# A change to a kernel

A Trainium2 kernel in raw Bass. Each change is traced through the code before it is run; then its result is given, and at the end why.

## The inputs

From the reference program:

~~~python
D_MODEL = 1024
BATCH = 1
SEQ = 1024
DEPTH = 2
CHUNK = 64
Q_BLOCK = 128
HEAD_DIM = 64
EPS = 1e-5
NEG = -1e30
A_HEADS = 4
A_V_DIM = 2 * HEAD_DIM
B_HEADS = 4
B_KV_HEADS = 2
B_GROUP = B_HEADS // B_KV_HEADS
B_WINDOW = 128
B_WIN_CHUNKS = B_WINDOW // CHUNK
C_HEADS = 4
N_ALIBI = A_HEADS + B_HEADS
D_MIX = A_HEADS * A_V_DIM + B_HEADS * HEAD_DIM + C_HEADS * HEAD_DIM
D_FF = 4 * D_MODEL
SPLIT_SIZES = (
    A_HEADS * 2 * HEAD_DIM,
    A_HEADS * 2 * HEAD_DIM,
    A_HEADS * A_V_DIM,
    B_HEADS * HEAD_DIM,
    B_KV_HEADS * HEAD_DIM,
    B_KV_HEADS * HEAD_DIM,
    C_HEADS * HEAD_DIM,
    C_HEADS * HEAD_DIM,
    C_HEADS * HEAD_DIM,
    C_HEADS,
)
D_IN = sum(SPLIT_SIZES)
kernel_name = "hybrid_diff_swa_sink_fox_block"
_drawn_inputs = setup_inputs
def setup_inputs(seed: int = 0) -> dict:
    key = jax.random.key(seed)
    ks = jax.random.split(key, 13)
    nrm = jax.random.normal
    f32 = jnp.float32
    x = nrm(ks[0], (BATCH, SEQ, D_MODEL), f32)
    w_in = nrm(ks[1], (DEPTH, D_MODEL, D_IN), f32) * D_MODEL ** -0.5
    a_lambda = 0.1 * nrm(ks[2], (DEPTH, 4, HEAD_DIM), f32)
    a_subln = 1.0 + 0.02 * nrm(ks[3], (DEPTH, A_V_DIM), f32)
    b_sinks = 0.5 * nrm(ks[4], (DEPTH, B_HEADS), f32)
    c_fbias = 3.0 + 0.5 * nrm(ks[5], (DEPTH, C_HEADS), f32)
    w_out = nrm(ks[6], (DEPTH, D_MIX, D_MODEL), f32) * D_MIX ** -0.5
    g_mix = 1.0 + 0.02 * nrm(ks[7], (DEPTH, D_MODEL), f32)
    g_mlp = 1.0 + 0.02 * nrm(ks[8], (DEPTH, D_MODEL), f32)
    w_up = nrm(ks[9], (DEPTH, D_MODEL, D_FF), f32) * D_MODEL ** -0.5
    w_down = nrm(ks[10], (DEPTH, D_FF, D_MODEL), f32) * D_FF ** -0.5
    g_final = 1.0 + 0.02 * nrm(ks[11], (D_MODEL,), f32)
    return {"x": x, "w_in": w_in, "a_lambda": a_lambda, "a_subln": a_subln, "b_sinks": b_sinks,
            "c_fbias": c_fbias, "w_out": w_out, "g_mix": g_mix, "g_mlp": g_mlp,
            "w_up": w_up, "w_down": w_down, "g_final": g_final}
def setup_inputs(seed=0):
    import zlib
    import numpy as np
    out = dict(_drawn_inputs(seed))
    spreads = {}
    factors = {'a_subln': 4.618, 'b_sinks': 37.517, 'g_final': 23.147, 'c_fbias': 22.976, 'g_mlp': 4.792}
    for name, (base, spread) in spreads.items():
        noise = np.random.default_rng([zlib.crc32(name.encode()), seed]).standard_normal(out[name].shape)
        drawn = base * np.exp(spread * noise) if base else spread * noise
        out[name] = __import__('jax').numpy.asarray(drawn.astype(out[name].dtype))
    for name, factor in factors.items():
        out[name] = (out[name] * factor).astype(out[name].dtype)
    return out
~~~

## The kernel

This version passes the check below. Parts that the changes do not touch are left out, as marked.

~~~python
import math
from contextlib import ExitStack
import numpy as np
import concourse.bass as bass
from concourse import mybir
F32 = mybir.dt.float32
F32R = mybir.dt.float32r
ALU = mybir.AluOpType
ACT = mybir.ActivationFunctionType
AX = mybir.AxisListType
P = 128
BANK = 512
KB = 1024
class Half:
    def __init__(self, index, step, units, slab=None, side=0):
        self.index, self.step, self.units, self.slab, self.side = index, step, units, slab, side
        self.blocks = sum(n for _, _, n in units)
        self.last = False
# ... lines 19 to 22 left out
        self.step, self.first, self.half = step, first, half
        self.values = None
        self.pieces, self.ends, self.ended, self.split = [], None, None, []
        self.turns_v = None
# ... lines 27 to 30 left out
def hybrid_encoder(nc, x, w_in, a_lambda, a_subln, b_sinks, c_fbias, w_out, g_mix, g_mlp,
                   w_up, w_down, g_final, out):
    _, S, D = x.shape
    DEPTH = w_in.shape[0]
    HD = a_lambda.shape[2]
# ... lines 36 to 40 left out
    NC = D // P
    NQ = S // P
# ... lines 43 to 46 left out
    OFF_BQ = OFF_AV + AH * 2 * HD
# ... lines 48 to 56 left out
    ORDER = [("B", 0), ("B", 1), ("C", 0), ("C", 1), ("A", 0), ("A", 1), ("A", 2), ("A", 3)]
    PAIRS = len(ORDER)
    FIRST_A = 4
# ... lines 60 to 63 left out
    Q, K, V_ = 0, 1, 2
    SLABS = [None, (0, Q), (0, K), (0, V_), (1, Q), (2, K), (2, Q), (2, V_)]
# ... lines 66 to 77 stand in the diff
    EVACS = IN + NPARTIAL + 8 + GROUPS * 2 * NC
    FFN_LOAD, FFN_DONE, FFN_EVAC = IN + 9, IN + 8, IN + NPARTIAL + 8
    NSPLIT = IN - 1
    NTURNS = sum(1 for s in SLABS if s and s[1] == V_)
    def slab_of(p, kind):
        return SLABS.index((0 if ORDER[p][0] == "B" and kind != Q else p, kind))
# ... lines 84 to 89 left out
    NT = PAIRS * NQ
# ... lines 91 to 93 left out
        return i + 1 - blocks, blocks
    def phases(t):
# ... lines 96 to 106 stand in the diff
        halves.append(Half(len(halves), step, units, slab, side))
        return halves[-1]
    for t in range(NT + 1):
        mine = []
        if t:
            grp, b = ORDER[(t - 1) // NQ][0], window(t - 1)[1]
            if grp == "A":
                mine = [add_half(t - 1, [(0, at, min(4, b - at))]) for at in range(0, b, 4)]
            elif 2 * b <= 4:
                mine = [add_half(t - 1, [(0, 0, b), (1, 0, b)])]
            else:
                mine = [add_half(t - 1, [(j, at, min(4, b - at))]) for j in range(2) for at in range(0, b, 4)]
            mine[-1].last = True
        for slab in MIX_AT.get(t, []):
            mine += [add_half(None, [(0, 4 * side, 4)], slab, side) for side in range(2)]
        for k, half in enumerate(mine or [None]):
# ... lines 123 to 128 left out
    for h in halves:
        if h.slab is None:
            h.used = used
            used += 1
            same = [o.used + 1 for o in halves[:h.index] if o.slab is None and (o.index - h.index) % 2 == 0]
            h.frees = same[-1] if same else 0
# ... lines 135 to 185 stand in the diff
        for j in range(2):
            at = (j + 2 if len(now) >= 4 else j) if wide else 0
            now[min(at, len(now) - 1)].exps.append(j)
        now[1 if wide and len(now) >= 4 else 0].second = wide
    def load_done(n):
        return n if n < EXTRA else n - 1
# ... lines 192 to 196 left out
    with ExitStack() as ctx:
        def sem(name):
            return ctx.enter_context(nc.semaphore(name))
        base = (nc.sbuf_base + 31) // 32 * 32
        def place(name, shape, offset, dtype=F32):
            return nc.alloc_sbuf_tensor_at(name, shape, dtype, offset=base + offset)
        W_AT, REGION_AT, PT_AT = 0, (20 * KB, 84 * KB), 148 * KB
        TMP_AT, RMS_AT, GATE_AT, X_AT, T_AT = 156 * KB, 160 * KB, 164 * KB, 168 * KB, 200 * KB
# ... lines 205 to 215 left out
        first_rows = place("first_rows", [P, NQ, D], REGION_AT[1])
# ... lines 217 to 223 left out
        causal_raw = place("causal_raw", [P, P], PT_AT)
        lam_raw = place("lam_raw", [P, DEPTH * 4 * HD], PT_AT + 4 * KB)
        lam_prod_place = place("lam_prod", [P, DEPTH * 2 * HD], PT_AT + 6 * KB)
        sq_sum = place("sq_sum", [P, S], TMP_AT)
        part = place("part", [P, S], TMP_AT)
# ... lines 229 to 236 stand in the diff
        def small(name, shape, dtype=F32):
            t = place(name, shape, cursor[0], dtype)
# ... lines 239 to 246 stand in the diff
        causal = small("causal", [P, P], F32R)
        NPAR = (2 * DEPTH + 1) * NC
        param = small("param", [P, 64])
        mix_gain = small("mix_gain", [P, DEPTH * NC])
        q_scale = small("q_scale", [P, PAIRS])
# ... lines 252 to 258 left out
        rms_col = small("rms_col", [P, NQ])
# ... lines 260 to 263 left out
        row_sum = small("row_sum", [P, 8])
        sink_exp = small("sink_exp", [P, 8])
        inv_sum = small("inv_sum", [P, 8])
        lam_ratio = small("lam_ratio", [P, 8])
        a_sum = small("a_sum", [P, AH * NQ])
# ... lines 269 to 274 stand in the diff
        w_hi_done = sem("w_hi_done")
        w_split = sem("w_split")
        slab_done = sem("slab_done")
# ... lines 278 to 313 left out
        o_summed = sem("o_summed")
        o_normed = sem("o_normed")
        o_squared = sem("o_squared")
# ... lines 317 to 322 left out
        setup_pool = sem("setup_pool")
        setup_dve = sem("setup_dve")
        setup_act = sem("setup_act")
        setup_pe = sem("setup_pe")
# ... lines 327 to 332 left out
        def w_slot(l, done):
            return (DONE * l + done) % 2
# ... lines 335 to 339 left out
        def _(sp):
# ... lines 341 to 358 left out
            for l in range(DEPTH):
                win = w_dram(w_in, l)
                def load_proj(s):
                    if s == 0:
                        return load(l, s, halves_of(win[:, :, D_IN - P:D_IN]))
                    p, kind = SLABS[s]
                    grp, n = ORDER[p]
                    if grp == "B" and kind == Q:
                        at = OFF_BQ + HD * n
# ... lines 368 to 373 left out
                if l == 0:
                    sp.dma_start(lam_raw[:], a_lambda.rearrange("(o l) k d -> o (l k d)", o=1).to_broadcast([P, DEPTH * 4 * HD])).then_inc(bc_loaded, 16)
                    sp.dma_start(sink_raw[:], b_sinks.rearrange("(o l) h -> o (l h)", o=1).to_broadcast([P, DEPTH * BH])).then_inc(bc_loaded, 16)
# ... lines 377 to 382 left out
                def load_out(k):
                    load(l, OUT + k if k < 4 else OUT + k + 1, halves_of(wo[:, :, k * P:(k + 1) * P]))
# ... lines 385 to 387 left out
                for k in range(3):
                    load_out(k)
                for c in range(LATE):
                    restore(c)
                load_out(3)
# ... lines 393 to 403 stand in the diff
                    with sp.Fori(0, NC // 2) as m:
                        for j in range(2):
# ... lines 406 to 412 left out
                sp.dma_start(out_rows[:, :, i * w:(i + 1) * w], rows[:, :, i * w:(i + 1) * w]).then_inc(out_done, 16)
            sp.wait_ge(out_done, 4 * 16)
# ... lines 415 to 428 stand in the diff
            def norm_squares(n):
                for k in range(NC):
                    pool.wait_ge(squared, NC * n + k + 1)
                    if k == 0:
                        if n:
                            pool.wait_ge(ss_done, n)
                        nc.gpsimd.tensor_tensor(sq_sum[:], ring[0][:], ones[:, 0:1].to_broadcast([P, S]),
                                                ALU.mult).then_inc(sq_added, 1)
                    else:
                        pool.wait_ge(sq_added, NC * n + k)
                        nc.gpsimd.tensor_tensor(sq_sum[:], sq_sum[:], ring[k % 2][:], ALU.add).then_inc(sq_added, 1)
# ... lines 440 to 446 stand in the diff
                    o = o_out[:, FIRST_A + n].rearrange("p (b e) -> p b e", e=P)
                    nc.gpsimd.tensor_tensor(o, o, o_inv[:, n * NQ:(n + 1) * NQ].unsqueeze(2).to_broadcast([P, NQ, P]),
                                            ALU.mult).then_inc(o_scaled, 1)
                for n in range(2, IN):
# ... lines 451 to 453 left out
                for n in range(OUT, OUT + 3):
                    low_weights(n)
                scale_head(2)
                low_weights(OUT + 3)
                pool.wait_ge(w_hi_done, LOADS * l + EXTRA + 1)
# ... lines 459 to 464 stand in the diff
        def _(act):
            A = nc.scalar
            def split_load(l, n):
                act.wait_ge(w_loaded, 32 * LOADS * l + 32 * n + 32)
                if n == EXTRA:
                    A.activation(xw_hi[:].rearrange("p i k n -> p (i k) n"), w_raw[:, 0:2 * NPARTIAL],
                                 ACT.Copy).then_inc(w_hi_done, 1)
                    return
                d = load_done(n)
                if DONE * l + d > 1:
                    act.wait_ge(slab_done, DONE * l + d - 1)
                A.activation(w_hi[:, w_slot(l, d)], w_raw[:], ACT.Copy).then_inc(w_hi_done, 1)
            def prepare(n, k, c, h_hi, gain, square=True):
                if square:
                    if NC * n + k >= 2:
                        act.wait_ge(sq_added, NC * n + k - 1)
                    A.activation(ring[k % 2][:], xt[:, c], ACT.Square).then_inc(squared, 1)
# ... lines 482 to 510 left out
            for l in range(DEPTH):
                here, there = l % 2, (l + 1) % 2
                q_hi, k_hi, v_parts, probs = q_his[there], k_his[there], v_partss[there], probss[there]
                def part_high(s):
                    p, kind = SLABS[s]
                    if kind == V_:
                        act.wait_ge(v_turned, NTURNS * l + sum(1 for z in SLABS[1:s + 1] if z[1] == V_))
                        A.activation(v_parts[:, kv_slot(p), :, 0], ps[1][:].rearrange("p (b d) -> p b d", d=P),
                                     ACT.Copy).then_inc(part_hi, 1)
                        return
                    act.wait_ge(evacuated, EVACS * l + s + 1)
                    dst = q_hi[:, q_slot(p)] if kind == Q else k_hi[:, kv_slot(p)]
                    A.activation(dst, part[:], ACT.Copy).then_inc(part_hi, 1)
# ... lines 524 to 547 left out
                def exponentials(t, j):
                    p, i = t // NQ, t % NQ
                    grp, n = ORDER[p]
                    width, at = window(t)[1] * P, (2 * t + j) % 8
                    act.wait_ge(max_done, NT * l + t + 1)
                    total = a_sum[:, n * NQ + i:n * NQ + i + 1] if grp == "A" and j == 0 else row_sum[:, at:at + 1]
# ... lines 554 to 560 left out
                def half_high(half):
                    act.wait_ge(turned, NHALF * l + half.index + 1)
                    bank = bank_of(l, half)
                    src = ps[2][:, BANK * bank:BANK * bank + half.blocks * P]
                    if half.slab is not None:
                        c = chunk_of(half.slab)
                        A.activation(wide_hi[here][:, half.slab, at_slab(half)], src, ACT.Copy,
                                     scale=mix_gain[:, NC * l + c:NC * l + c + 1]).then_inc(pt_hi_done, 1)
                        return
                    if NUSED * l + half.frees:
                        act.wait_ge(pt_used, NUSED * l + half.frees)
                    A.activation(pt_hi[:, bank, 0:half.blocks], src.rearrange("p (b q) -> p b q", q=P),
                                 ACT.Copy).then_inc(pt_hi_done, 1)
                def finish_o(t):
                    p, i = t // NQ, t % NQ
                    grp, n = ORDER[p]
                    act.wait_ge(o_summed, NT * l + t + 1)
                    if grp == "A":
                        if NQ * (AH * l + n) + i:
                            act.wait_ge(o_squared, NQ * (AH * l + n) + i)
                        A.activation(o_junk[:], o_out[:, p, i * P:(i + 1) * P], ACT.Square,
                                     accum_out=o_sq[:, n * NQ + i:n * NQ + i + 1]).then_inc(o_squared, 1)
                        return
                    act.wait_ge(inv_ready, NQ * FIRST_A * l + t + 1)
                    for j in range(2):
                        at = i * P + (HD * n if grp == "B" else HD * j)
                        o = o_out[:, j if grp == "B" else p, at:at + HD]
                        e = A.activation(o, o, ACT.Copy, scale=inv_sum[:, (2 * t + j) % 8:(2 * t + j) % 8 + 1])
                    e.then_inc(o_normed, 1)
                def rms_of_heads(n0, n1):
# ... lines 591 to 611 stand in the diff
                    half_high(half)
                h_hi = wide_hi[there]
# ... lines 614 to 620 stand in the diff
                u_hi = wide_hi[here]
                def next_weights(k, j):
                    act.wait_ge(w_loaded, 32 * (LOADS * l + FFN_LOAD + 2) + 32 * k + 32)
                    act.wait_ge(slab_done, DONE * l + FFN_DONE + 1 + k)
                    A.activation(w_hi[:, w_slot(l, FFN_DONE + j)], w_raw[:], ACT.Copy).then_inc(w_hi_done, 1)
# ... lines 626 to 666 left out
        def _(dve):
# ... lines 668 to 676 left out
            dve.wait_ge(setup_pool, 5)
# ... lines 678 to 682 left out
            V.memset(near[:, 0:CHUNK], NEG)
            V.memset(near[CHUNK:P, CHUNK:P], NEG)
# ... lines 685 to 691 stand in the diff
                dve.wait_ge(w_hi_done, LOADS * l + n + 1)
                j = w_slot(l, load_done(n))
                V.tensor_tensor(w_lo[:, j], w_raw[:], w_hi[:, j].bitcast(F32), ALU.subtract).then_inc(w_split, 1)
# ... lines 695 to 698 left out
            def invert_rms(n):
                dve.wait_ge(rms_done, n + 1)
                V.reciprocal(rms_col[:], rms_col[:]).then_inc(rms_inverted, 1)
            for c in range(NC):
                dve.wait_ge(x_turned, c + 1)
                V.tensor_copy(xt[:, c], ps[2 + c % 2][:]).then_inc(x_ready, 1)
# ... lines 705 to 709 left out
            for l in range(DEPTH):
# ... lines 711 to 713 left out
                def evacuate(s):
# ... lines 715 to 717 left out
                    p, kind = SLABS[s]
                    src = ps[s % 2 if s < 4 else 1]
# ... lines 720 to 725 left out
                def part_low(s):
                    p, kind = SLABS[s]
                    dve.wait_ge(part_hi, NSPLIT * l + s)
                    if kind == V_:
                        e = V.tensor_tensor(v_parts[:, kv_slot(p), :, 1], ps[1][:].rearrange("p (b d) -> p b d", d=P),
                                            v_parts[:, kv_slot(p), :, 0].bitcast(F32), ALU.subtract)
                    elif kind == Q:
                        e = V.tensor_tensor(q_lo[:, q_slot(p)], part[:], q_hi[:, q_slot(p)].bitcast(F32), ALU.subtract)
                    else:
                        e = V.tensor_tensor(k_lo[:, kv_slot(p)], part[:], k_hi[:, kv_slot(p)].bitcast(F32), ALU.subtract)
                    e.then_inc(split_done, 1)
# ... lines 737 to 855 left out
                def sum_values(t):
# ... lines 857 to 868 left out
                    else:
                        dst = o_out[:, p, i * P:(i + 1) * P].rearrange("p (m e) -> p m e", e=HD)
# ... lines 871 to 882 left out
                def add_out(k):
                    dve.wait_ge(x_back[k], 16 * (l + 1))
                    dve.wait_ge(slab_done, DONE * l + OUT + k + 1)
                    V.tensor_tensor(xt[:, k], ps[1][:], xt[:, k], ALU.add).then_inc(evacuated, 1)
                dve.wait_ge(x_spilled, 16 * NC * (l + 1))
                for s in slots:
# ... lines 889 to 893 left out
                    if s.first and t:
                        if ORDER[(t - 1) // NQ][0] == "A":
                            combine(t - 1)
                        else:
# ... lines 898 to 904 stand in the diff
                            evacuate(s.ends)
                        else:
# ... lines 907 to 912 stand in the diff
                        lambdas()
                    if t in SCALE_AT and s.first:
# ... lines 915 to 921 stand in the diff
                V.drain()
                o = o_out[:, PAIRS - 1].rearrange("p (b e) -> p b e", e=P)
                V.tensor_tensor(o, o, o_inv[:, 3 * NQ:4 * NQ].unsqueeze(2).to_broadcast([P, NQ, P]),
# ... lines 925 to 929 left out
                for f, c in enumerate(OFIN):
                    dve.wait_ge(x_back[c], 16 * (l + 1))
                    if c < NPARTIAL:
                        lasts += 1
                        dve.wait_ge(last_done, NPARTIAL * l + lasts)
                    else:
# ... lines 936 to 942 stand in the diff
                u_hi, u_lo = wide_hi[here], wide_lo[here]
                def next_weights(k, j):
                    dve.wait_ge(w_hi_done, LOADS * l + FFN_LOAD + 3 + k)
                    z = w_slot(l, FFN_DONE + j)
                    V.tensor_tensor(w_lo[:, z], w_raw[:], w_hi[:, z].bitcast(F32), ALU.subtract).then_inc(w_split, 1)
                def hidden(g, m, j):
                    dve.wait_ge(slab_done, DONE * l + FFN_DONE + 16 * g + 2 * m + (j + 1))
# ... lines 950 to 969 left out
                for k in range(NC):
                    dve.wait_ge(slab_done, DONE * l + FFN_DONE + 16 * (GROUPS - 1) + NC + k + 1)
                    V.tensor_tensor(xt[:, k], ps[k % 2][:], xt[:, k], ALU.add).then_inc(evacuated, 1)
# ... lines 973 to 980 left out
            for c in range(NC):
                dve.wait_ge(y_turned, c + 1)
                V.tensor_tensor(rows[:, :, c * P:(c + 1) * P], ps[FINAL_PS[c % 3]][:].rearrange("p (b d) -> p b d", d=P),
                                rms_col[:].unsqueeze(2).to_broadcast([P, NQ, P]), ALU.mult).then_inc(rows_done, 1)
        @block.tensor
        def _(pe):
# ... lines 987 to 993 stand in the diff
                for b in range(NQ):
                    mm = T.matmul(ps[2][:, b:b + 1], sq_sum[:, b * P:(b + 1) * P], ones[:], start=True, stop=True)
                mm.then_inc(ss_done, 1)
# ... lines 997 to 1003 stand in the diff
                for n, (w, h) in enumerate(((w0, h0), (w0, h1), (w1, h0))):
                    for t in range(S // BANK):
                        mm = T.matmul(ps[p][:, bass.ts(t, BANK)], w, h[:, bass.ts(t, BANK)],
                                      start=(start and n == 0), stop=(stop and n == 2))
# ... lines 1008 to 1021 stand in the diff
                h_hi, h_lo = wide_hi[here], wide_lo[here]
                q_hi, q_lo, k_hi, k_lo = q_his[there], q_los[there], k_his[there], k_los[there]
                v_parts, probs = v_partss[there], probss[there]
                def piece(s, c, p):
                    j = w_slot(l, s)
                    mm = accumulate(p, w_hi[:, j, c], w_lo[:, j, c], h_hi[:, c], h_lo[:, c], c == 0, c == NC - 1)
                    if c == NC - 1:
                        mm.then_inc(slab_done, 1)
                def project(s):
                    pe.wait_ge(w_split, LOADS * l + s + 1)
# ... lines 1032 to 1085 left out
                def dense(pieces):
                    for s, c in pieces:
# ... lines 1088 to 1105 left out
                        mm = accumulate(1, w_hi[:, j, chunk_of(c)], w_lo[:, j, chunk_of(c)], wide_hi[here][:, c],
                                        wide_lo[here][:, c], c == 0, c == LATE - 1)
                        if c == LATE - 1:
                            mm.then_inc(slab_done, 1)
                def turn_half(half):
# ... lines 1111 to 1113 left out
                    if half.slab is not None:
                        if half.slab < FIRST_A:
                            pe.wait_ge(o_normed, NQ * FIRST_A * l + NQ * (half.slab + 1 if half.slab >= 2 else 2))
                        else:
                            pe.wait_ge(o_scaled, AH * l + half.slab - FIRST_A + 1)
                        src = o_out[:, half.slab]
                    elif ORDER[half.step // NQ][0] == "A":
                        pe.wait_ge(combined, NQ * AH * l + half.step - NQ * FIRST_A + 1)
                    at = BANK * bank
                    for j, b0, n in half.units:
                        if half.slab is None:
                            src = probs[:, (2 * half.step + j) % 4]
# ... lines 1126 to 1132 stand in the diff
                    t = half.step
                    p, i = t // NQ, t % NQ
# ... lines 1135 to 1137 left out
                    if i == 0:
                        pe.wait_ge(split_done, NSPLIT * l + slab_of(p, V_))
                    if half.units[0][:2] == (0, 0) and NT * l + t >= 2:
                        pe.wait_ge(o_summed, NT * l + t - 1)
                    bank, at = bank_of(l, half), 0
                    w = P if grp == "A" else HD
                    for j, b0, n in half.units:
                        o = ps[3][:, BANK * (t % 2) + 2 * w * j:BANK * (t % 2) + 2 * w * (j + 1)]
                        e = slice(0, P) if grp == "A" else slice(j * HD, (j + 1) * HD)
                        for b in range(b0, b0 + n):
                            T.matmul(o.rearrange("p (h e) -> p h e", h=2), pt_hi[:, bank, at],
                                     v_parts[:, kv_slot(p), k0 + b, :, e], start=(b == 0), stop=False)
                            mm = T.matmul(o[:, 0:w], pt_lo[:, bank, at], v_parts[:, kv_slot(p), k0 + b, 0, e],
                                          start=False, stop=(b == blocks - 1))
                            at += 1
                    mm.then_inc(pt_used, 1)
                def out_piece(k, slab, p, start, stop):
                    j = w_slot(l, OUT + k)
                    return accumulate(p, w_hi[:, j, chunk_of(slab)], w_lo[:, j, chunk_of(slab)], wide_hi[here][:, slab],
                                      wide_lo[here][:, slab], start, stop)
                for s in slots:
# ... lines 1159 to 1162 left out
                    if s.turns_v is not None:
                        pe.wait_ge(evacuated, EVACS * l + slab_of(s.turns_v, V_) + 1)
                        turn(part, ps[1], NQ, v_turned)
                    dense(s.pieces[:early])
                    if s.second:
                        scores(t, 1)
                    dense(s.pieces[early:])
# ... lines 1170 to 1198 stand in the diff
                    p = FINAL_OUT_PS[f]
                    if f == 2:
                        pe.wait_ge(o_summed, NT * (l + 1))
                    else:
                        pe.wait_ge(evacuated, EVACS * l + IN + NPARTIAL + f - 2)
                    if k < NPARTIAL:
                        for i in range(2):
                            mm = accumulate(p, xw_hi[:, i, k], xw_lo[:, i, k], wide_hi[here][:, LATE + i],
                                            wide_lo[here][:, LATE + i], i == 0, i == 1)
                        mm.then_inc(last_done, 1)
                        continue
                    pe.wait_ge(w_split, LOADS * l + OUT + k + 2)
                    for slab in range(NC):
                        mm = out_piece(k, slab, p, slab == 0, slab == NC - 1)
                    mm.then_inc(slab_done, 1)
                f_hi, f_lo = wide_hi[there], wide_lo[there]
                u_hi, u_lo = wide_hi[here], wide_lo[here]
                def up(g, m, j, between=None):
# ... lines 1217 to 1220 left out
                    for n, c in enumerate(OFIN):
# ... lines 1222 to 1225 left out
                        mm = accumulate(j, w_hi[:, z, c], w_lo[:, z, c], f_hi[:, c], f_lo[:, c], n == 0, n == NC - 1)
# ... lines 1227 to 1262 left out
def kernel(**inputs):
# ... lines 1264 to 1267 left out
    for name in _INS:
        a = np.ascontiguousarray(inputs[name])
        arrays[f"in_{name}_dram"] = a
        args.append(nc.dram_tensor(f"in_{name}_dram", a.shape, mybir.dt.from_np(a.dtype), kind="ExternalInput").ap())
    shape = inputs["x"].shape
    args.append(nc.dram_tensor("out_0_dram", shape, F32, kind="ExternalOutput").ap())
# ... lines 1274 to 1276 left out
~~~

## The check

Each version is built for the chip and then run in the instruction-level simulator with its race detector on. The run must end, and the outputs must be finite and agree with the reference within bounds. A version can fail by a data race, a semaphore race, a deadlock, NaN or inf, wrong values, a read of memory that it has not written, or a refusal by the build. The simulator fills memory that was never written with NaN and refuses most reads of bytes that still belong to an earlier tile. The race detector takes semaphore waits and drains, with what follows from them, as order. Queue order serves between TensorE's matmuls and transposes, except in the row-tile case below; on another engine it does not order a compute instruction's write after an earlier compute instruction's read, whatever the distance. It also counts as data races, when nothing orders them, two engines on one PSUM bank and 32-partition quadrant, reads included; two matmuls from different row tiles of one tiling mode into one bank and quadrant; and two Pool instructions in which different Q7 cores both read or both write the same 16 partitions, the cores being counted from each operand's start partition. A wait on an engine's compute instruction covers its earlier compute instructions. Most reads of SBUF or PSUM bytes last written under another tensor's name are refused, padding included.

## Change 1, to the kernel above

~~~diff
--- before.py
+++ after.py
@@ -66,12 +66,11 @@
     for p in range(3, PAIRS):
         SLABS += [(p, Q), (p, K), (p, V_)]
     IN = len(SLABS)
-    FILL = [[4, 5], [6, 7]] + [[8 + 3 * n, 9 + 3 * n, 10 + 3 * n] for n in range(5)]
     OUT = IN
     EXTRA = IN + 4
     LATE = 6
-    NPARTIAL = 3
-    OFIN = [3, 4, 0, 5, 1, 6, 2, 7]
+    NPARTIAL = 4
+    OFIN = [4, 5, 0, 1, 6, 2, 7, 3]
     FINAL_OUT_PS = [0, 1, 3, 0, 1, 3, 0, 1]
     LOADS = IN + 9 + GROUPS * 2 * NC
     DONE = IN + 8 + GROUPS * 2 * NC
@@ -96,11 +95,10 @@
         return 1 if window(t)[1] <= 4 else 2
     PHASE0 = [sum(phases(u) for u in range(t)) for t in range(NT + 1)]
     NPHASE = PHASE0[NT]
-    PIECES = {0: [2] * 8, 1: [2] * 8, 2: [0, 3, 3, 3, 3, 4, 4, 4], 3: [3, 3, 3, 3, 3, 3, 3, 3]}
-    for p in range(FIRST_A, PAIRS - 1):
-        PIECES[p] = [2, 3, 3, 3, 3, 3, 3, 4]
-    PIECES[PAIRS - 1] = [2, 2, 2, 2, 2, 2, 3, 3]
-    MIX_AT = {54: [0], 55: [1, 2], 56: [3, 4], 57: [5], 61: [6]}
+    PIECES = {0: [2] * 8, 1: [3, 3, 2, 3, 3, 2, 0, 4], 2: [2, 2, 3, 3, 2, 4, 4, 4], 3: [4, 3, 3, 2, 2, 3, 3, 4],
+              4: [4, 3, 3, 2, 3, 3, 2, 4], 5: [4, 3, 3, 2, 3, 3, 2, 4], 6: [4, 3, 3, 2, 3, 3, 2, 3],
+              7: [3, 3, 3, 2, 2, 2, 3, 3]}
+    MIX_AT = {53: [0, 1], 54: [2, 3], 55: [4, 5], 61: [6]}
     SCALE_AT = {FIRST_A * NQ + 2 * NQ + 3: (0, 2), FIRST_A * NQ + 3 * NQ + 2: (2, 3)}
     halves, slots = [], []
     def add_half(step, units, slab=None, side=0):
@@ -135,51 +133,52 @@
         else:
             mix_ready[h.slab] = h.index + 1
     NUSED = used
-    for p in range(PAIRS):
-        mine = [s for s in slots if s.step // NQ == p]
-        if p == PAIRS - 1:
-            todo = [(OUT + k, c) for k in range(NPARTIAL) for c in range(LATE)]
-        else:
-            todo = [(s, c) for s in FILL[p] for c in range(NC)]
-        held = 0
-        for i in range(NQ):
-            now = [s for s in mine if s.step % NQ == i]
-            want = PIECES[p][i] + held
-            for k, s in enumerate(now):
-                if i == 0 and k == 0 and p >= 2:
-                    continue
-                n = -(-want // (len(now) - k))
-                for _ in range(n):
-                    if not todo:
-                        break
-                    s.pieces.append(todo.pop(0))
-                    want -= 1
-                    if not todo or todo[0][0] != s.pieces[-1][0]:
-                        s.ends = s.pieces[-1][0]
-                        break
-            held = want
-        assert not todo and (p == PAIRS - 1 or held == 0), (p, todo, held)
-        if 2 <= p:
-            mine[0].turns_v = p
+    mix_slot = {s.half.slab: n for n, s in enumerate(slots) if s.half and s.half.slab is not None}
+    todo = [(s, c) for s in range(4, IN) for c in range(NC)] + [(OUT + k, c) for k in range(NPARTIAL) for c in range(LATE)]
+    held = 0
+    for t in range(NT):
+        now = [(n, s) for n, s in enumerate(slots) if s.step == t]
+        held += PIECES[t // NQ][t % NQ]
+        total = held
+        for k, (n, s) in enumerate(now):
+            if s.turns_v is not None:
+                continue
+            for _ in range(held - total + -(-total * (k + 1) // len(now))):
+                if not todo or (todo[0][0] == OUT and n < mix_slot[todo[0][1]] + 2):
+                    break
+                s.pieces.append(todo.pop(0))
+                held -= 1
+                if not todo or todo[0][0] != s.pieces[-1][0]:
+                    s.ends = s.pieces[-1][0]
+                    if s.ends < IN and SLABS[s.ends][1] == V_:
+                        slots[n + 1].turns_v = SLABS[s.ends][0]
+                    break
+    assert not todo and not held, (todo, held)
+    def load_of(done):
+        return done if done < EXTRA else done + 1
     last = None
     for n, s in enumerate(slots):
         s.values = last.half if last and last.half and last.half.slab is None else None
         if s.values and s.values.last:
             s.summed = s.values.step
         s.stored = last.summed if last else None
-        done = slots[n - 1].ends if n else None
-        if done is not None and (done >= IN or SLABS[done][1] != V_):
-            s.ended = done
-        if s.turns_v is not None:
-            assert s.ended is None
-            s.ended = slab_of(s.turns_v, V_)
-        if n and slots[n - 1].ends is not None:
-            e = slots[n - 1].ends
-            s.split = [e + 2] if e + 2 < EXTRA else []
-            if e + 2 == EXTRA - 1:
+        if last and last.ends is not None:
+            s.ended = last.ends
+            n2 = load_of(last.ends + 2)
+            slots[n + 2 if n2 == EXTRA + 1 else n].split.append(n2)
+            if last.ends + 2 == EXTRA - 1:
                 extra = slots[n + 3]
         last = s
-    extra.split = [EXTRA]
+    extra.split.append(EXTRA)
+    for n, s in enumerate(slots):
+        if s.ends is not None and s.ends < IN:
+            p, kind = SLABS[s.ends]
+            if kind == V_:
+                assert p < 3 or max(m for m, o in enumerate(slots) if o.values and o.values.step // NQ == p - 2) < n + 1
+                assert n + 1 <= min(m for m, o in enumerate(slots) if o.step == NQ * p)
+            else:
+                assert p < 2 or (p, kind) == (2, K) or s.step >= NQ * (p - 1)
+                assert n + 2 <= min(m for m, o in enumerate(slots) if o.step == NQ * p), (n, p, kind)
     for t in range(NT):
         now = [s for s in slots if s.step == t and (s.half is None or s.half.slab is None)]
         wide = phases(t) == 2
@@ -229,8 +228,7 @@
         xw_hi = place("xw_hi", [P, 2, NPARTIAL, P], RMS_AT, F32R)
         inv_rms = place("inv_rms", [P, S], RMS_AT)
         cum = place("cum", [P, S], GATE_AT)
-        o_junk = place("o_junk", [P, P], GATE_AT)
-        xw_lo = place("xw_lo", [P, 2, NPARTIAL, P], GATE_AT + KB, F32R)
+        xw_lo = place("xw_lo", [P, 2, NPARTIAL, P], GATE_AT, F32R)
         o_out = place("o_out", [P, PAIRS, S], X_AT)
         xt = place("xt", [P, NC, S], X_AT)
         cursor = [T_AT]
@@ -239,8 +237,9 @@
             cursor[0] += (4 * int(np.prod(shape[1:])) + 31) // 32 * 32
             assert base + cursor[0] <= nc.sbuf_usable_end
             return t
-        ident = small("ident", [P, P])
+        ident_raw = place("ident_raw", [P, P], PT_AT + 7 * KB)
         ident_r = small("ident_r", [P, P], F32R)
+        ident = ident_r[:].bitcast(F32)
         ones = small("ones", [P, 1])
         far = small("far", [P, S])
         near = small("near", [P, 2 * P])
@@ -269,6 +268,7 @@
         o_sq = small("o_sq", [P, AH * NQ])
         o_inv = small("o_inv", [P, AH * NQ])
         wait_slot = small("wait_slot", [P, 1])
+        o_junk = small("o_junk", [P, P])
         par_raw = place("par_raw", [64, P], TMP_AT)
         ps = [ctx.enter_context(nc.psum_tensor(f"ps{i}", [P, 2 * BANK], F32)) for i in range(4)]
         w_loaded = sem("w_loaded")
@@ -393,11 +393,12 @@
                 c0 = chunk_of(LATE)
                 load(l, EXTRA, [(w_raw[:, NPARTIAL * i:NPARTIAL * (i + 1)].rearrange("p a n -> p (a n)"),
                                  wo[:, c0 + i, 0:NPARTIAL * P]) for i in range(2)])
+                load_out(4)
                 restore(6)
-                load_out(4)
+                load_out(5)
+                load_out(6)
                 restore(7)
-                for k in range(5, NC):
-                    load_out(k)
+                load_out(7)
                 up = w_dram(w_up, l).rearrange("p c (g m j n) -> g m j p c n", g=GROUPS, j=2, n=P)
                 down = w_down[l].rearrange("(g c p) (m j n) -> g m j p c n", p=P, c=NC, j=2, n=P)
                 with sp.Fori(0, GROUPS) as g:
@@ -415,14 +416,14 @@
         @block.gpsimd
         def _(pool):
             pool.memset(par_raw[:], 0.0).then_inc(setup_pool, 1)
-            pool.memset(ident[:], 0.0).then_inc(setup_pool, 1)
+            pool.memset(ident_raw[:], 0.0).then_inc(setup_pool, 1)
             pool.memset(causal_raw[:], 0.0).then_inc(setup_pool, 1)
             pool.iota(far[:], [[-1, S]], base=S - P, channel_multiplier=1,
                       allow_small_or_imprecise_dtypes=True).then_inc(setup_pool, 1)
             pool.iota(near[:], [[-1, 2 * P]], base=P, channel_multiplier=1,
                       allow_small_or_imprecise_dtypes=True).then_inc(setup_pool, 1)
             pool.wait_ge(setup_pool, 5)
-            pool.affine_select(out=ident[:], in_=ident[:], compare_op=ALU.not_equal, fill=1.0, base=0,
+            pool.affine_select(out=ident_raw[:], in_=ident_raw[:], compare_op=ALU.not_equal, fill=1.0, base=0,
                                pattern=[[-1, P]], channel_multiplier=1).then_inc(setup_pool, 1)
             pool.affine_select(out=causal_raw[:], in_=causal_raw[:], compare_op=ALU.is_ge, fill=NEG, base=0,
                                pattern=[[-1, P]], channel_multiplier=1).then_inc(setup_pool, 1)
@@ -440,7 +441,7 @@
             for l in range(DEPTH):
                 def low_weights(n):
                     pool.wait_ge(w_hi_done, LOADS * l + n + 1)
-                    j = w_slot(l, n)
+                    j = w_slot(l, load_done(n))
                     nc.gpsimd.tensor_tensor(w_lo[:, j], w_raw[:], w_hi[:, j].bitcast(F32), ALU.subtract).then_inc(w_split, 1)
                 def scale_head(n):
                     pool.wait_ge(o_inv_done, 3 * l + (1 if n < 2 else 2))
@@ -459,6 +460,8 @@
                 nc.gpsimd.tensor_tensor(xw_lo[:].rearrange("p i k n -> p (i k) n"), w_raw[:, 0:2 * NPARTIAL],
                                         xw_hi[:].rearrange("p i k n -> p (i k) n").bitcast(F32),
                                         ALU.subtract).then_inc(w_split, 1)
+                low_weights(EXTRA + 1)
+                low_weights(EXTRA + 2)
                 norm_squares(2 * l)
                 norm_squares(2 * l + 1)
         @block.scalar
@@ -591,21 +594,25 @@
                     act.wait_ge(o_var, 3 * l + (1 if n0 == 0 else n0))
                     A.activation(o_inv[:, n0 * NQ:n1 * NQ], o_inv[:, n0 * NQ:n1 * NQ], ACT.Sqrt).then_inc(o_rms, 1)
                 for s in slots:
-                    if s.ended is not None and s.ended < IN:
+                    if s.turns_v is not None:
                         part_high(s.ended)
+                    ahead = s.half and s.half.slab is None and s.step > FIRST_A * NQ and s.step % NQ >= 4
+                    if ahead:
+                        half_high(s.half)
                     for j in s.exps:
                         exponentials(s.step, j)
                     if s.stored is not None:
                         finish_o(s.stored)
-                    if s.half:
+                    if s.half and not ahead:
                         half_high(s.half)
+                    if s.ended is not None and s.ended < IN and s.turns_v is None:
+                        part_high(s.ended)
                     for n in s.split:
                         split_load(l, n)
                     if s.step in SCALE_AT and s.first:
                         rms_of_heads(*SCALE_AT[s.step])
                 if slots[-1].summed is not None:
                     finish_o(slots[-1].summed)
-                split_load(l, EXTRA + 1)
                 finish_o(NT - 1)
                 rms_of_heads(3, 4)
                 for half in MIX_LAST:
@@ -614,7 +621,7 @@
                 for f, c in enumerate(OFIN):
                     act.wait_ge(evacuated, EVACS * l + IN + NPARTIAL + f + 1)
                     prepare(2 * l, f, c, h_hi, 2 * NC * l + NC + c)
-                    if c in (3, 4, 5):
+                    if c in (4, 5):
                         split_load(l, OUT + c + 3)
                     if c >= 6:
                         split_load(l, FFN_LOAD + c - 6)
@@ -685,7 +692,7 @@
             dve.wait_ge(setup_pe, 1)
             V.tensor_copy(param[:], ps[1][:, 0:64])
             dve.wait_ge(setup_pool, 7)
-            V.tensor_copy(ident_r[:], ident[:])
+            V.tensor_copy(ident_r[:], ident_raw[:])
             V.tensor_copy(causal[:], causal_raw[:])
             V.drain()
             def split_load(l, n):
@@ -898,7 +905,7 @@
                             invert_sums(t - 1)
                     if s.second:
                         biased_max(t, 1)
-                    if s.ended is not None and s.ended < IN:
+                    if s.turns_v is not None:
                         part_low(s.ended)
                     if s.ends is not None:
                         if s.ends < IN:
@@ -907,6 +914,8 @@
                             add_out(s.ends - OUT)
                     if s.half:
                         half_low(s.half)
+                    if s.ended is not None and s.ended < IN and s.turns_v is None:
+                        part_low(s.ended)
                     if s.summed is not None:
                         sum_values(s.summed)
                     if l == 0 and t == NQ and s.first:
@@ -915,7 +924,6 @@
                         variances(*SCALE_AT[t])
                     if t - 1 in SCALE_AT and s.first:
                         invert_heads(*SCALE_AT[t - 1])
-                split_load(l, EXTRA + 1)
                 sum_values(NT - 1)
                 variances(3, 4)
                 invert_heads(3, 4)
@@ -936,7 +944,7 @@
                         dve.wait_ge(slab_done, DONE * l + OUT + c + 1)
                     V.tensor_tensor(xt[:, c], ps[FINAL_OUT_PS[f]][:], xt[:, c], ALU.add).then_inc(evacuated, 1)
                     h_low(2 * NC * l + NC + f + 1, h_hi, h_lo, c, 2 * NC * l + NC + c)
-                    if c in (3, 4, 5):
+                    if c in (4, 5):
                         split_load(l, OUT + c + 3)
                     if c >= 6:
                         split_load(l, FFN_LOAD + c - 6)
@@ -987,7 +995,7 @@
             T = nc.tensor
             def turn(src, dst, count, done):
                 for b in range(count):
-                    tr = T.transpose(dst[:, b * P:(b + 1) * P], src[:, b * P:(b + 1) * P], ident[:])
+                    tr = T.transpose(dst[:, b * P:(b + 1) * P], src[:, b * P:(b + 1) * P], ident)
                 tr.then_inc(done, 1)
             def sum_squares(n):
                 pe.wait_ge(sq_added, NC * n + NC)
@@ -997,7 +1005,7 @@
             def spread_rms(n):
                 pe.wait_ge(rms_inverted, n + 1)
                 for b in range(NQ):
-                    mm = T.matmul(ps[2][:, b * P:(b + 1) * P], rms_col[:, b:b + 1].to_broadcast([P, P]), ident[:],
+                    mm = T.matmul(ps[2][:, b * P:(b + 1) * P], rms_col[:, b:b + 1].to_broadcast([P, P]), ident,
                                   start=True, stop=True)
                 mm.then_inc(rms_spread, 1)
             def accumulate(p, w0, w1, h0, h1, start, stop):
@@ -1008,14 +1016,14 @@
                 return mm
             pe.wait_ge(setup_pool, 6)
             pe.wait_ge(par_loaded, 16 * (2 * DEPTH + 3))
-            T.transpose(ps[1][:, 0:64], par_raw[:], ident[0:64, 0:64]).then_inc(setup_pe, 1)
+            T.transpose(ps[1][:, 0:64], par_raw[:], ident_raw[0:64, 0:64]).then_inc(setup_pe, 1)
             def turn_x(c):
                 if c % 2 == 0:
                     pe.wait_ge(x_loaded[c // 2], 16)
                 if c >= 2:
                     pe.wait_ge(x_ready, c - 1)
                 for b in range(NQ):
-                    tr = T.transpose(ps[2 + c % 2][:, b * P:(b + 1) * P], first_rows[:, b, c * P:(c + 1) * P], ident[:])
+                    tr = T.transpose(ps[2 + c % 2][:, b * P:(b + 1) * P], first_rows[:, b, c * P:(c + 1) * P], ident_raw[:])
                 tr.then_inc(x_turned, 1)
             for l in range(DEPTH):
                 here, there = l % 2, (l + 1) % 2
@@ -1126,7 +1134,7 @@
                             if ORDER[half.step // NQ][0] != "A":
                                 pe.wait_ge(exp_done, 2 * NT * l + 2 * half.step + j + 1)
                         for b in range(b0, b0 + n):
-                            tr = T.transpose(ps[2][:, at:at + P], src[:, b * P:(b + 1) * P], ident[:])
+                            tr = T.transpose(ps[2][:, at:at + P], src[:, b * P:(b + 1) * P], ident)
                             at += P
                     tr.then_inc(turned, 1)
                 def values(half):
@@ -1170,29 +1178,29 @@
                     if t == NT:
                         if s.first:
                             pe.wait_ge(scores_read, NPHASE * (l + 1))
-                            pe.wait_ge(w_split, LOADS * l + OUT + 4)
+                            pe.wait_ge(w_split, LOADS * l + EXTRA + 2)
                         for slab in (0, 1) if s.first else (2, 3):
-                            out_piece(3, slab, 0, slab == 0, False)
+                            out_piece(4, slab, 0, slab == 0, False)
                     if s.half:
                         turn_half(s.half)
                     if s.values:
                         values(s.values)
-                out_piece(3, 4, 0, False, False)
+                out_piece(4, 4, 0, False, False)
                 values(slots[-1].half)
-                out_piece(3, 5, 0, False, False)
+                out_piece(4, 5, 0, False, False)
                 pe.wait_ge(pt_split, NHALF * l + mix_ready[LATE])
-                out_piece(3, LATE, 0, False, False)
+                out_piece(4, LATE, 0, False, False)
                 pe.wait_ge(evacuated, EVACS * l + IN + NPARTIAL)
-                pe.wait_ge(w_split, LOADS * l + EXTRA + 2)
-                for slab in range(5):
-                    out_piece(4, slab, 1, slab == 0, False)
+                pe.wait_ge(w_split, LOADS * l + EXTRA + 3)
+                for slab in range(3):
+                    out_piece(5, slab, 1, slab == 0, False)
                 for half in MIX_LAST:
                     turn_half(half)
-                for slab in range(5, NC - 1):
-                    out_piece(4, slab, 1, False, False)
+                for slab in range(3, NC - 1):
+                    out_piece(5, slab, 1, False, False)
                 pe.wait_ge(pt_split, NHALF * (l + 1))
-                out_piece(3, NC - 1, 0, False, True).then_inc(slab_done, 1)
-                out_piece(4, NC - 1, 1, False, True).then_inc(slab_done, 1)
+                out_piece(4, NC - 1, 0, False, True).then_inc(slab_done, 1)
+                out_piece(5, NC - 1, 1, False, True).then_inc(slab_done, 1)
                 for f, k in enumerate(OFIN):
                     if f < 2:
                         continue
~~~

### Trace

1. The hunks in order.
 - Constants: FILL goes, NPARTIAL 3→4, OFIN is reordered.
 - PIECES and MIX_AT: new dense-piece and mix times.
 - Slot builder: one queue, `turns_v` set after each V slab, new `split` rules, asserts.
 - SBUF: `xw_lo` to GATE_AT, `o_junk` to the small area, `ident_raw` at PT_AT+7KB, `ident` becomes a view of `ident_r`.
 - SP: order of load_out and restore.
 - Pool: `load_done`, two more low_weights.
 - ACT: `ahead`, part_high moved, two splits dropped from their old places. DVE: likewise.
 - PE: ident names; the tail uses k=4,5 instead of 3,4.

2. Does the piece count close? The PIECES sums are 16, 20, 24, 24, 24, 24, 23, 21 = 176. IN = 8+15 = 23, so todo is 19·8 + 4·6 = 176. Slab s ends at cumulative 8(s-3): slab 6 at t=10, 7 at 13, 8 at 17, 10 at 22, 19 at 46, 20 at 48, 21 at 51, 22 at 54. Slab 8 is (3,Q), 17 ≥ 16; slab 20 is (7,Q), 48 ≥ 48. The turn slot after 19 is t47's first and takes nothing; its second slot takes all 4. Both asserts hold on these counts.

3. Does a mix write of `wide_hi[here]` overtake a projection still reading h? MIX_AT starts at 53, and slab 22 ends at 54. Its pieces: t52 c=0,1,2; t53 c=3,4,5 (six slots); t54 c=6,7. Mixes at 53 write chunks 0,1, at 54 write 2,3, at 55 write 4,5. Each chunk's last read precedes, in PE order, the transpose whose `turned` ACT waits on. DVE follows through pt_hi_done. No overlap.

4. OUT pieces: t55 c=0,1,2; t56 c=3,4,5. Slab 5's last mix slot is t55's sixth, and +2 is t56's second, where c=5 falls. OUT ends t56, OUT+1 t58, OUT+2 in t61's third slot, OUT+3 in t63's second. All 24 pieces are used and held is 0.

5. Order of splits. After OUT+1, OUT+3 is split at t59 and EXTRA at t61's second slot. After OUT+2, n is t61's fourth slot and n+2 is t62's second: EXTRA+1. After OUT+3: EXTRA+2 in t64's first slot. The order is ascending, as w_loaded and w_hi_done need. EXTRA+1 has d=OUT+4 and waits slab_done for OUT+2, which is finished.

6. Can the PE tail deadlock? At t==NT it waits `w_split >= LOADS*l + EXTRA + 2`, met by load EXTRA+1, split at t62. Later it waits EXTRA+3, met by EXTRA+2. ACT splits that after half_high in t64's first slot, whose turn_half PE issues before the wait. The SP load of EXTRA+2 stands behind restore(6), and slab 6 turns at t61. load_out(7) stands behind restore(7), and MIX_LAST is turned before the final sums. No cycle in the printed lines; restore's own wait is left out.

7. Pool: `w_slot(l, load_done(n))` gives EXTRA+1→OUT+4, the slot out_piece(4) reads, and EXTRA+2→OUT+5. The EXTRA+3 and EXTRA+4 splits come at c=4 and 5 on ACT and DVE, then FFN at 6 and 7. PE's k=6 waits OUT+8 = EXTRA+3's count. w_split increments stay serialised through w_raw's reuse and w_hi_done. scale_head(2) waits for the invert at t59; low_weights(OUT+3) is needed at t62. The place of scale_head(0),(1) is left out; slab 22's low part is now needed at t52, the slot of their invert, so they must stand after low_weights(22). Nothing printed puts them before it.

8. Final sums. OFIN puts partials 0,1,2,3 at f=2,3,5,7, so last_done counts 1..4 with NPARTIAL*l. Full slabs 4,5,6,7 raise slab_done in that order: 4+4 = 8, matching DONE. PSUM for f=3 is ps[0], waiting one final evacuation; f=4 ps[1], two; f=5 ps[3], three. They match FINAL_OUT_PS.

9. Space: xw_hi and xw_lo are 2·4·128·4 = 4096 bytes, filling 160–164 and 164–168 KB exactly. The raw load view takes 8 of w_raw's 8 blocks. `o_junk` left GATE_AT, so ACT's squares no longer share it. The small area loses 512 bytes and gains 512. ident_raw lies at PT+7..7.5 KB, beyond lam_prod's 6..7 KB and below TMP.

10. Who writes `ident` before its first read? DVE copies into ident_r, then drains. turn_x and the parameter transpose use ident_raw after setup_pool 6. spread_rms waits rms_inverted, a later DVE increment. Zeros and ones survive float32r. ident_raw is overwritten as P^T storage only after x_turned, x_ready and the norm chain.

11. `ahead`: ACT waits `turned` before the exponentials of the same slot. PE's turn_half needs combined(t-1), whose exponentials lie in t-1's slots, and scores(t,1), which needs DVE's reading of the first scores, not ACT's exponentials. frees refers two halves back. No cycle is visible.

12. V turned in mid-pair: ACT waits v_turned; PE's turn waits the evacuation from the slot before; where the turn falls in the same slot as scores(t,1), DVE part_low waits part_hi after biased_max(t,1), and PE issues scores(t,1) after the turn. The v_parts slot of p-2 is free by the assert, and PE order with v_turned carries it. Moved Q/K part_low sits in slot n+1, and scores come from n+2. The ps[1] wait in dense is left out.

13. Nothing printed fails. The riskiest new access is the mix write at t53 into wide_hi[here] while slab 22 is still summed; the per-chunk PE order in front of `turned` in half_high closes it. The remaining risk sits in unseen waits, chiefly a deadlock. The forecast is a pass.

Verdict before the run: it passes the check (chance of passing: 77 in 100).

### Result

The version passed the check. It also gave the right result on a Trainium2 chip.

## Why change 1 passed

A near version failed with a data race:

~~~text
PsumBankConflict: PSUM bank conflict (core 0): PE WRITE(ps3) and the earlier Activation WRITE(ps3) both use PSUM bank 6, partitions 0-31, and nothing orders them: the earlier instruction is Activation instruction #306 and engine PE is only synchronized with Activation instructions through #304.
Prior Instruction I-1446 : ACT Activation wait:S[o_squared]>=2 out=[dt.float32@ps3_set+256:[[1024, 128], [1, 128]], dt.float32@o_sq_115_set+2:[[32, 128], [1, 1]]] in=[dt.float32@o_out_87_set+4352:[[8192, 128], [1, 128]], 0, 1, 0] func=ActivationFunctionType.Square  update:S[o_squared]++1
[cut]
~~~

From that version to this one (the hunks that bear on the fault; 8 others are left out):

~~~diff
--- before.py
+++ after.py
@@ -238,6 +238,7 @@
             assert base + cursor[0] <= nc.sbuf_usable_end
             return t
-        ident = small("ident", [P, P])
+        ident_raw = place("ident_raw", [P, P], PT_AT + 7 * KB)
         ident_r = small("ident_r", [P, P], F32R)
+        ident = ident_r[:].bitcast(F32)
         ones = small("ones", [P, 1])
         far = small("far", [P, S])
@@ -268,4 +269,5 @@
         o_inv = small("o_inv", [P, AH * NQ])
         wait_slot = small("wait_slot", [P, 1])
+        o_junk = small("o_junk", [P, P])
         par_raw = place("par_raw", [64, P], TMP_AT)
         ps = [ctx.enter_context(nc.psum_tensor(f"ps{i}", [P, 2 * BANK], F32)) for i in range(4)]
@@ -580,5 +582,5 @@
                         if NQ * (AH * l + n) + i:
                             act.wait_ge(o_squared, NQ * (AH * l + n) + i)
-                        A.activation(ps[3][:, BANK * (t % 2) + 2 * P:BANK * (t % 2) + 3 * P], o_out[:, p, i * P:(i + 1) * P], ACT.Square,
+                        A.activation(o_junk[:], o_out[:, p, i * P:(i + 1) * P], ACT.Square,
                                      accum_out=o_sq[:, n * NQ + i:n * NQ + i + 1]).then_inc(o_squared, 1)
                         return
~~~

The easiest place to break was the scratch output of `finish_o`. With `NPARTIAL = 4`, `xw_lo` is 2·4·128·4 = 4096 bytes and fills GATE_AT, so `o_junk` needs a new home. Here it is `small("o_junk", [P, P])`, in SBUF; its 512 bytes replace those of the old `ident`, which becomes a view of `ident_r`. Successive squares on ACT are ordered by the wait on `o_squared`.

The near version wrote the square to `ps[3][:, BANK * (t % 2) + 2 * P:...]`. In its message, offset 4352 in `o_out` is 4·1024 + 256: p = 4, i = 2, so t = 34, whose half of ps3 is bank 6. The PE write is likely `values` of step 36 (the message does not name it), in the same bank. Its wait is `o_summed, NT * l + t - 1` = 35, the very count that also releases ACT's square of step 34. No printed PE wait covers that square, and the message says PE knows ACT only through #304, while the square is #306. The columns need not overlap.

The deciding rule, one bank and 32-partition quadrant for two engines only in order, is in the message and in the Trainium skill's PSUM page, which calls the collision a hardware error. The near version on a chip: not run.

The trace in hindsight. The forecast was right. Step 9 came nearest to the real risk: it adds up the full GATE_AT range and the 512-for-512 swap, and notes that `o_junk` left GATE_AT. It never says that the new place must stay out of ps[3], where the printed wait of `values` for the bank is `o_summed`, which does not cover ACT's square; step 13 instead ranks the mix write at t53 as riskiest. On recount, 176 pieces, slab 22 ending at t54, OUT+2 in the third slot of t61, and EXTRA+1 split in the second slot of t62 all hold. Steps 6, 7 and 12 left doubts on unprinted lines: the wait in `restore`, the place of `scale_head(0)` and `scale_head(1)`, and the ps[1] wait in `dense`. The pass shows that none of them fails in this run.

To carry over. When a grown buffer pushes out a scratch output, check the new place against every engine that uses it; in PSUM, check by whole bank and quadrant that the other engine's wait covers the scratch write itself, not just the event that released it.
